# A change to a kernel

A Trainium2 kernel in Tile. Each change is traced through the code before it is run; then its result is given, and at the end why.

## The inputs

From the reference program:

~~~python
D_MODEL = 1024
BATCH = 1
SEQ = 1024
DEPTH = 1
MEM_LEN = 256
EPS = 1e-6
GLA_HEADS = 4
GLA_DK = 64
GLA_DV = 128
GLA_RANK = 16
GLA_TAU = 16.0
GLA_CHUNK = 64
SWA_HEADS = 8
SWA_KV_HEADS = 2
SWA_DH = 64
WINDOW = 128
REL_BUCKETS = 32
REL_MAX_DIST = 128
CROSS_HEADS = 4
CROSS_DH = D_MODEL // CROSS_HEADS
D_FF = 2816
CONV_WIDTH = 3
GLA_KW = GLA_HEADS * GLA_DK
GLA_VW = GLA_HEADS * GLA_DV
SWA_QW = SWA_HEADS * SWA_DH
SWA_KVW = SWA_KV_HEADS * SWA_DH
D_MIX = GLA_VW + SWA_QW
IN_SPLITS = (GLA_KW, GLA_KW, GLA_VW, GLA_VW, GLA_RANK, SWA_QW, SWA_KVW, SWA_KVW)
D_IN = 2320
kernel_name = "hybrid_gla_swa_parallel_heads"
_drawn_inputs = setup_inputs
def setup_inputs(seed: int = 0) -> dict:
    key = jax.random.key(seed)
    ks = jax.random.split(key, 24)
    f32 = jnp.float32
    def nrm(k, shape, scale):
        return jax.random.normal(k, shape, f32) * scale
    def gain(k, shape):
        return 1.0 + 0.02 * jax.random.normal(k, shape, f32)
    return {
        "x": nrm(ks[0], (BATCH, SEQ, D_MODEL), 1.0),
        "mem": nrm(ks[1], (BATCH, MEM_LEN, D_MODEL), 1.0),
        "norm_mix": gain(ks[2], (DEPTH, D_MODEL)),
        "w_in": nrm(ks[3], (DEPTH, D_MODEL, D_IN), D_MODEL ** -0.5),
        "w_alpha": nrm(ks[4], (DEPTH, GLA_RANK, GLA_KW), GLA_RANK ** -0.5),
        "b_alpha": nrm(ks[5], (DEPTH, GLA_KW), 0.1),
        "gla_gain": gain(ks[6], (DEPTH, GLA_DV)),
        "rel_bias": nrm(ks[7], (REL_BUCKETS, SWA_HEADS), 0.5),
        "sinks": nrm(ks[8], (DEPTH, SWA_HEADS), 0.5),
        "w_out": nrm(ks[9], (DEPTH, D_MIX, D_MODEL), D_MIX ** -0.5),
        "norm_cross": gain(ks[10], (DEPTH, D_MODEL)),
        "norm_mem": gain(ks[11], (DEPTH, D_MODEL)),
        "w_q_c": nrm(ks[12], (DEPTH, D_MODEL, D_MODEL), D_MODEL ** -0.5),
        "w_k_c": nrm(ks[13], (DEPTH, D_MODEL, D_MODEL), D_MODEL ** -0.5),
        "w_v_c": nrm(ks[14], (DEPTH, D_MODEL, D_MODEL), D_MODEL ** -0.5),
        "w_o_c": nrm(ks[15], (DEPTH, D_MODEL, D_MODEL), D_MODEL ** -0.5),
        "norm_ffn": gain(ks[16], (DEPTH, D_MODEL)),
        "w_up": nrm(ks[17], (DEPTH, D_MODEL, 2 * D_FF), D_MODEL ** -0.5),
        "conv_w": nrm(ks[18], (DEPTH, CONV_WIDTH, 2 * D_FF), CONV_WIDTH ** -0.5),
        "conv_b": nrm(ks[19], (DEPTH, 2 * D_FF), 0.01),
        "w_down": nrm(ks[20], (DEPTH, D_FF, D_MODEL), D_FF ** -0.5),
        "norm_final": gain(ks[21], (D_MODEL,)),
    }
def setup_inputs(seed=0):
    import zlib
    import numpy as np
    out = dict(_drawn_inputs(seed))
    spreads = {}
    factors = {'norm_mix': 3.032,
     'b_alpha': 2.792,
     'gla_gain': 6.208,
     'sinks': 28.939,
     'norm_cross': 8.0,
     'norm_mem': 8.0,
     'norm_ffn': 12.017,
     'conv_b': 24.029,
     'norm_final': 7.523}
    for name, (base, spread) in spreads.items():
        noise = np.random.default_rng([zlib.crc32(name.encode()), seed]).standard_normal(out[name].shape)
        drawn = base * np.exp(spread * noise) if base else spread * noise
        out[name] = __import__('jax').numpy.asarray(drawn.astype(out[name].dtype))
    for name, factor in factors.items():
        out[name] = (out[name] * factor).astype(out[name].dtype)
    return out
~~~

## The kernel

This version passes the check below. Parts that the changes do not touch are left out, as marked.

~~~python
import math
from contextlib import ExitStack, contextmanager
import numpy as np
import concourse.bass as bass
import concourse.tile as tile
from concourse import mybir
from concourse.masks import make_identity
F32 = mybir.dt.float32
F32R = mybir.dt.float32r
BF16 = mybir.dt.bfloat16
I32 = mybir.dt.int32
AF = mybir.ActivationFunctionType
# ... lines 13 to 15 left out
P = 128
T = 1024
D = 1024
NT = T // P
NK = D // P
MEM = 256
DFF = 2816
NJ = DFF // P
EPS = 1e-6
BUCKETS = 32
NREL = 383
# ... lines 27 to 33 stand in the diff
    m = np.zeros((BUCKETS + 1, NREL), np.float32)
    for i in range(NREL):
        n = 255 - i
        if not 0 <= n < 128:
            m[BUCKETS, i] = 1.0
# ... lines 39 to 44 left out
class Layer:
    def __init__(self, ctx, tc, a, out):
        self.tc, self.nc, self.a, self.out = tc, tc.nc, a, out
        e = ctx.enter_context
        self.const = e(tc.tile_pool(name="const", bufs=1))
# ... lines 50 to 56 left out
    def pool(self, name, side="left"):
        with self.tc.tile_pool(name=name, bufs=1, side=side, reuse_waits="tile") as p:
            yield lambda tag, shape=(P, T), dt=F32, bufs=1: p.tile(list(shape), dt, name=self.name(tag), tag=tag,
                                                                  bufs=bufs)
    def wslot(self, s, shape=(P, NK, P)):
        return self.wnew("w", shape, F32R, NW)
    def stage(self, shape=(P, NK, P)):
        return self.wnew("st", shape, F32, 3)
    def small(self, s, shape, dt=F32, bufs=3):
        return self.tiny.tile(list(shape), dt, name=self.name(s), tag=s, bufs=bufs)
    def bc_tile(self, s):
        return self.const.tile([P, T], F32, name=self.name(s), tag="bc", bufs=1)
    @contextmanager
    def banks(self, **roles):
        with self.tc.tile_pool(name=self.name("psum"), bufs=1, space=PSUM, reuse_waits="tile") as self.psum:
            self.roles = roles
            yield
    def bank(self, role):
        return self.psum.tile([P, 512], F32, name=self.name("ps" + role), tag=role, bufs=self.roles[role])
    def split(self, src, hi, lo, gain=None):
        nc = self.nc
        if gain is None:
            h = nc.scalar.copy(out=hi, in_=src)
            l = nc.vector.tensor_tensor(out=lo, in0=src, in1=hi.bitcast(F32), op=ALU.subtract)
        else:
            h = nc.scalar.mul(out=hi, in_=src, mul=gain)
# ... lines 83 to 101 stand in the diff
        mm(out, lhsT=lh, rhs=rl, start=False, stop=False)
        mm(out, lhsT=ll, rhs=rh, start=False, stop=stop)
    def proj_t(self, w, act, evac, order=range(NK), role="F"):
        hi, lo = w
        order = list(order)
        for h in range(2):
            ps = self.bank(role)
            for k in order:
                xh, xl = act(k, h)
                self.mm3(ps, hi[:, k], lo[:, k], xh, xl, k == order[0], k == order[-1])
            evac(slice(512 * h, 512 * h + 512), ps)
    @staticmethod
    def whole(tiles):
        return lambda k, h: tuple(t[:, 512 * h:512 * h + 512] for t in tiles[k])
    def rsqrt(self, dst, ssq, n, width):
        nc = self.nc
        for f in self.rsqrt_steps(dst, ssq, n, width):
            f()
    def rsqrt_steps(self, dst, ssq, n, width):
# ... lines 121 to 124 left out
        def guess():
            nc.vector.tensor_scalar(out=v, in0=ssq, scalar1=1.0 / n, scalar2=EPS, op0=ALU.mult, op1=ALU.add)
            nc.scalar.activation(out=t, in_=v, func=AF.Ln)
            nc.scalar.activation(out=y, in_=t, func=AF.Exp, scale=-0.5)
        def newton():
            nc.vector.tensor_tensor(out=t, in0=y, in1=y, op=ALU.mult)
            nc.vector.tensor_tensor(out=t, in0=t, in1=v, op=ALU.mult)
            nc.vector.tensor_scalar(out=t, in0=t, scalar1=-0.5, scalar2=1.5, op0=ALU.mult, op1=ALU.add)
            nc.vector.tensor_tensor(out=dst, in0=y, in1=t, op=ALU.mult)
        return guess, newton
    def sumsq(self, src, acc, n):
        junk = self.const.tile([P, T], BF16, name=self.name("junk"), tag="junk", bufs=1)
        self.nc.scalar.activation(out=junk[:, :n], in_=src, func=AF.Square, accum_out=acc)
    def broadcast_rows(self, cols, bc, halves=(0, 1), role="O"):
        nc = self.nc
        for h in halves:
            ps = self.bank(role)
            for i in range(4):
                nc.tensor.matmul(ps[:, i * P:(i + 1) * P], rhs=self.ident, start=True, stop=True,
                                 lhsT=cols[:, 4 * h + i:4 * h + i + 1].to_broadcast([P, P]))
            nc.scalar.copy(out=bc[:, 512 * h:512 * h + 512], in_=ps)
    def rstd_of_sum(self, sq):
        nc = self.nc
        ps = self.bank("O")
        for i in range(NT):
            nc.tensor.matmul(ps[:, i:i + 1], lhsT=sq[:, i * P:(i + 1) * P], rhs=self.ones[:, 0:1],
                             start=True, stop=True)
        r = self.small("rstd", [P, NT])
        self.rsqrt(r, ps[:, :NT], D, NT)
        return r
    def act_set(self, s, after):
        with self.tc.issue_after(after.ins):
            self.nc.scalar.preload_act_table_set(s)
    def constants(self):
        nc, a, const = self.nc, self.a, self.const
        nc.scalar.preload_act_table_set(EXP_LN)
        self.ident = const.tile([P, P], F32, name="ident")
        make_identity(nc, self.ident)
        self.ones = const.tile([P, P], F32, name="ones")
        nc.vector.memset(self.ones, 1.0)
        rows = [("norm_mix", a["norm_mix"], 8), ("norm_mem", a["norm_mem"], 8), ("norm_cross", a["norm_cross"], 8),
                ("norm_ffn", a["norm_ffn"], 8), ("gla_gain", a["gla_gain"], 1), ("conv_b", a["conv_b"], 44),
                ("cw0", a["conv_w"][:, 0], 44), ("cw1", a["conv_w"][:, 1], 44), ("cw2", a["conv_w"][:, 2], 44)]
        self.vec = const.tile([P, 2 * P], F32, name="vec")
# ... lines 169 to 180 stand in the diff
        nc.tensor.transpose(ps[:, :at], v[:at, :], self.ident[:at, :at])
        nc.vector.tensor_copy(out=self.vec[:, base:base + at], in_=ps[:, :at])
        self.vec_at += at
    def masks(self, keep):
        nc, const = self.nc, self.const
        self.mask_cum = keep("mask_cum", [P, P], F32)
        self.mask_rev = keep("mask_rev", [P, P], F32)
        self.mask_att = keep("mask_att", [P, P], I32)
        for m in (self.mask_cum, self.mask_rev):
            nc.gpsimd.memset(m, 1.0 / 16)
            nc.gpsimd.memset(m[0:64, 64:128], 0.0)
            nc.gpsimd.memset(m[64:128, 0:64], 0.0)
        nc.gpsimd.affine_select(out=self.mask_cum, in_=self.mask_cum, pattern=[[1, P]], compare_op=ALU.is_ge,
                                fill=0.0, base=0, channel_multiplier=-1)
# ... lines 195 to 200 stand in the diff
    def swa_bias(self, new):
        nc, a = self.nc, self.a
        oh = new("oh", [BUCKETS + 1, NREL])
        nc.sync.dma_start(out=oh, in_=a["onehot"])
        rel = self.small("rel", [BUCKETS + 1, 8], bufs=1)
        nc.vector.memset(rel[BUCKETS:BUCKETS + 1], NEG)
        nc.sync.dma_start(out=rel[:BUCKETS], in_=a["rel_bias"])
        ps = self.bank("O")
# ... lines 209 to 211 left out
        line = self.dram.tile([8, NREL], F32, name="line")
        nc.gpsimd.dma_start(out=line, in_=sb)
        skew = self.dram.tile([8, P * NREL], F32, name="skew")
        for g in range(2):
            hs = slice(4 * g, 4 * g + 4)
            nc.sync.dma_start(out=skew[hs].rearrange("h (q i) -> h q i", i=NREL),
                              in_=line[hs].unsqueeze(1).to_broadcast([4, P, NREL]))
        src = skew[:, 127:127 + P * (NREL - 1)].rearrange("h (q i) -> q h i", i=NREL - 1)
        self.bias = [new("bias", [P, 4, 256], bufs=2) for _ in range(2)]
        for g in range(2):
            nc.sync.dma_start(out=self.bias[g], in_=src[:, 4 * g:4 * g + 4, 0:256])
        srow = self.small("srow", [1, 8], bufs=1)
        nc.sync.dma_start(out=srow, in_=a["sinks"])
        ps = self.bank("O")
# ... lines 226 to 232 left out
        nc.vector.tensor_scalar(out=self.nsink, in0=self.sink, scalar1=-1.0, scalar2=None, op0=ALU.mult)
    def memory(self, new):
        nc, a = self.nc, self.a
        rows = []
        for i in range(2):
            t = self.stage((P, T))
            nc.sync.dma_start(out=t, in_=a["mem"][0, i * P:(i + 1) * P, :])
            rows.append(t)
        ssq = self.small("mssq", [P, 2], bufs=1)
        r = self.small("mrs", [P, 2], bufs=1)
        for i in range(2):
            self.sumsq(rows[i], ssq[:, i:i + 1], T)
# ... lines 245 to 252 stand in the diff
                for i in range(2):
                    nc.tensor.transpose(ps[:, (2 * q + i) * P:(2 * q + i + 1) * P],
                                        rows[i][:, (k + q) * P:(k + q + 1) * P], self.ident)
            for q in range(2):
                self.split(ps[:, q * MEM:(q + 1) * MEM], mh[k + q], ml[k + q], self.v("norm_mem", k + q))
        self.k_d = self.dram.tile([4, P, T], F32, name="k_d")
        self.v_d = self.dram.tile([4, P, T], F32, name="v_d")
        def save(src, d, part):
            t = new("la", [P, 2, MEM], F32R, 4)
            self.split(src, t[:, 0], t[:, 1])
            dst = d.rearrange("p (s x m) -> p s x m", s=2, x=2)[:, :, part]
            nc.gpsimd.dma_start(out=dst, in_=t.bitcast(F32))
        yield
        wv = a["w_v_c"][0].rearrange("(kt p) c -> p kt c", p=P)
        for c in range(0, 4, 2):
# ... lines 268 to 276 stand in the diff
                    for i in range(2):
                        for q in range(2):
                            save(ps[i][:, q * MEM:(q + 1) * MEM], self.v_d[c + q], i)
                yield
        for h in range(4):
            for d in range(2):
                ps = self.bank("O")[:, :MEM]
                wh, wl = self.load_cols(a["w_k_c"][0], (2 * h + d) * P)
                for k in range(NK):
                    self.mm3(ps, wh[:, k], wl[:, k], mh[k], ml[k], k == 0, k == NK - 1)
                save(ps, self.k_d[h], d)
                yield
    def load_x(self, keep, new, rows):
        for i in rows:
# ... lines 291 to 332 stand in the diff
        w = self.a["w_in"][0].rearrange("(kt p) c -> p kt c", p=P)
        hs, ls = [], []
        for g in range(ks.start, ks.stop, step):
            m = min(step, ks.stop - g)
            pieces, at = [], 0
# ... lines 338 to 350 stand in the diff
        evac(i, ps)
    def rows_a(self, keep, new):
        nc = self.nc
        self.ga = keep("ga", [P, NT, 16])
        self.sv = new("sv", [P, NT, P])
        self.gva = keep("gva", [P, NT, P])
        def evac(i, ps):
            r = self.rstd[:, i:i + 1]
            nc.scalar.mul(out=self.ga[:, i], in_=ps[:, 0:16], mul=r)
# ... lines 360 to 383 stand in the diff
        with self.tc.issue_after(after.ins):
            for t in self.gr:
                last = self.nc.scalar.activation(out=t, in_=t, func=AF.Silu)
        self.act_set(EXP_LN, last)
    def cols_in(self, t, w, scale):
        for _ in self.cols_parts(t, w, scale):
            pass
        return t
    def cols_parts(self, t, w, scale):
        hi, lo = w
        for h in range(2):
            sl = slice(512 * h, 512 * h + 512)
            ps = self.bank("F")
            for k in range(NK):
                xh, xl = self.xact(k, h)
                self.mm3(ps, hi[:, k], lo[:, k], xh, xl, k == 0, k == NK - 1)
            self.nc.vector.scalar_tensor_tensor(out=t[:, sl], in0=ps, scalar=scale, in1=self.rstd_bc[:, sl],
                                                op0=ALU.mult, op1=ALU.mult)
            yield
    def cols_gla(self, keep):
        w = self.a["w_in"][0]
        self.gk, self.gq, self.gr = [], [], []
        for tiles, tag, c0, n, scale in ((self.gr, "gr", 1024, 4, 1.0), (self.gk, "gk", 256, 2, 1.0),
                                         (self.gq, "gq", 0, 2, 0.125)):
# ... lines 408 to 423 stand in the diff
        nc.scalar.dma_start(out=wal[:16], in_=a["w_alpha"][0])
        nc.scalar.dma_start(out=wal[16:17], in_=a["b_alpha"])
        at = new("att", [17, T])
        nc.vector.memset(at, 1.0)
        for h in range(2):
            ps = self.bank("S")
            for i in range(4):
                nc.tensor.transpose(ps[:16, i * P:(i + 1) * P], self.ga[:, 4 * h + i], self.ident)
            nc.vector.tensor_copy(out=at[:16, 512 * h:512 * h + 512], in_=ps[:16])
        self.la = []
        for g in range(NT // 2):
            ps = self.bank("S")
            for i in range(2):
                nc.tensor.matmul(ps[:, 256 * i:256 * i + 256], lhsT=at[:, (2 * g + i) * P:(2 * g + i + 1) * P],
# ... lines 438 to 441 left out
            nc.scalar.activation(out=e, in_=e, func=AF.Exp, scale=-1.0)
# ... lines 443 to 445 left out
            self.la.append(la)
    def gla_decays(self, new):
        nc = self.nc
        self.ke = []
        for g in range(NT // 2):
            pg = self.bank("S")
# ... lines 452 to 457 left out
            pk = self.bank("S")
            for i in range(2):
                for t in range(2):
                    c = 256 * i + P * t
                    nc.tensor.transpose(pk[:, c:c + P], self.gk[t][:, (2 * g + i) * P:(2 * g + i + 1) * P], self.ident)
            nc.vector.tensor_tensor(out=kf, in0=pk, in1=kf, op=ALU.mult)
            self.ke.append(ke)
        self.dec = new("dec", [P, 2, 16])
        for h in range(2):
            sl = slice(512 * h, 512 * h + 512)
            for t in range(2):
                ps = self.bank("S")
# ... lines 470 to 472 left out
                                     rhs=self.mask_cum, start=True, stop=True)
                eb, en = new("eb", [P, 512], bufs=2), new("eb", [P, 512], bufs=2)
                nc.scalar.activation(out=eb, in_=ps, func=AF.Exp)
                nc.scalar.activation(out=en, in_=ps, func=AF.Exp, scale=-1.0)
                nc.vector.tensor_copy(out=self.dec[:, t, 8 * h:8 * h + 8],
# ... lines 478 to 484 stand in the diff
        self.att2 = new("att", [P, 2, 4, P])
# ... lines 486 to 498 stand in the diff
                    self.gla_output(i - 2, o, new)
                for _ in range(late):
                    next(memory)
                po = self.gla_products(i, states)
                if i + 2 < NT:
                    states = self.gla_states(i + 2, states[4], new)
                    self.gla_attention(i + 2)
                o = self.gla_norm(po, new)
            for _ in memory:
                pass
            self.gla_output(NT - 2, o, new)
        for u in range(2):
            for h in range(2):
                hi, lo = self.og[u][h]
                for t in range(2):
                    self.mix[2 * u + t, h] = (hi[:, t], lo[:, t])
    def gla_states(self, i, state, new):
        nc = self.nc
        ps = [self.bank("S").rearrange("p (q t v) -> p q t v", q=2, t=2) for _ in range(2)]
# ... lines 518 to 525 left out
        for n in range(4):
            nxt = new("S", [P, 2, P], bufs=5)
            for t in range(2):
                nc.vector.scalar_tensor_tensor(out=nxt[:, t], in0=state[:, t],
                                               scalar=self.dec[:, t, 2 * i + n:2 * i + n + 1],
                                               in1=ps[n % 2][:, n // 2, t], op0=ALU.mult, op1=ALU.add)
            state = nxt
            states.append(nxt)
        return states
    def gla_attention(self, i):
        nc = self.nc
        pa = [self.bank("S").rearrange("p (n i) -> p n i", n=4) for _ in range(2)]
        for q in range(2):
            tk = slice((i + q) * P, (i + q + 1) * P)
            for h in range(4):
                t, p = h // 2, h % 2
                pr = slice(64 * p, 64 * p + 64)
                nc.tensor.matmul(pa[p][:, 2 * q + t], lhsT=self.gk[t][pr, tk], rhs=self.gq[t][pr, tk],
                                 start=True, stop=True)
        mask = self.mask_att.unsqueeze(1).to_broadcast([P, 4, P])
        for p in range(2):
            nc.vector.copy_predicated(out=self.att2[:, p], mask=mask, data=pa[p])
    def gla_products(self, i, states):
        mm = self.nc.tensor.matmul
        po = [self.bank("F").rearrange("p (n v) -> p n v", n=4) for _ in range(2)]
        for q in range(2):
            for t in range(2):
                for p in range(2):
                    first = q == t == 0
                    mm(po[p][:, 2 * q + t], lhsT=self.att2[:, p, 2 * q + t], rhs=self.gla_v(i + q, 2 * t + p),
                       start=first, stop=False, skip_group_check=not first)
        for q in range(2):
            for t in range(2):
                for c, p in ((0, 0), (1, 1), (0, 1), (1, 0)):
                    pr = slice(64 * p, 64 * p + 64)
                    c0 = (i + q) * P + 64 * c
                    mm(po[p][64 * c:64 * c + 64, 2 * q + t], lhsT=self.gq[t][pr, c0:c0 + 64],
                       rhs=states[2 * q + c][pr, t], start=False, stop=True, skip_group_check=q + t > 0)
        return po
    def gla_norm(self, po, new):
        nc = self.nc
        ssq = self.small("gssq", [P, 8])
        for p in range(2):
            sq = new("lse", [P, 512], bufs=2).rearrange("p (n v) -> p n v", n=4)
            nc.scalar.activation(out=sq, in_=po[p], func=AF.Square)
            nc.vector.tensor_reduce(out=ssq[:, 4 * p:4 * p + 4], in_=sq, axis=mybir.AxisListType.X, op=ALU.add)
        r = self.small("grs", [P, 8])
        self.rsqrt(r, ssq, P, 8)
        o = [new("o", [P, 4, P], bufs=2) for _ in range(2)]
# ... lines 575 to 578 left out
    def gla_output(self, i, o, new):
        nc = self.nc
        tk = slice(i * P, (i + 2) * P)
        sl = slice((i % 4) * P, (i % 4 + 2) * P)
        for u in range(2):
# ... lines 584 to 591 left out
            hi, lo = self.og[u][i // 4]
            self.split(gated, hi[:, :, sl], lo[:, :, sl])
    def swa(self, new, fill):
        nc = self.nc
        self.ow_d = self.dram.tile([2, 2, 2, P, T], F32, name="ow_d")
        with self.tc.manual_schedule(engines={mybir.EngineType.PE}):
            probs, last = self.swa_softmax(0, new)
            for b in range(NT):
# ... lines 600 to 603 left out
                pts = self.swa_transposed(b, done, new)
# ... lines 605 to 616 left out
        ps = [[self.bank("S").rearrange("p (t k) -> p t k", t=2) for _ in range(2)] for _ in range(2)]
# ... lines 618 to 651 left out
    def swa_transposed(self, b, probs, new):
        nc = self.nc
        out = []
        for j in range(self.swa_keys(b)[1] // P):
            for g in range(2):
# ... lines 657 to 660 left out
                pts = new("pts", [P, 512], bufs=9)
# ... lines 662 to 664 left out
    def swa_values(self, b, pts, new):
# ... lines 666 to 675 left out
        for s, t in enumerate(ow):
            for u in range(2):
                dst = self.ow_d[s, u, b // 4].rearrange("p (t q) -> p t q", t=2)[:, :, (b % 4) * P:(b % 4 + 1) * P]
                src = t[:, 256 * u:256 * u + 256].bitcast(F32).rearrange("p (t q) -> p t q", t=2)
                nc.gpsimd.dma_start(out=dst, in_=src)
    def swa_mix(self):
        for h in range(2):
            for u in range(2):
                hi, lo = (self.xnew("x", [P, 2, 512], F32R, 16) for _ in range(2))
# ... lines 685 to 688 left out
    def mix_out(self, new, hcnew):
# ... lines 690 to 694 left out
        for j in range(NK):
            c = slice(j * P, (j + 1) * P)
            pieces = [(lambda t: t[:, 0:4], w[0:512, c].rearrange("(kt p) c -> p kt c", p=P))]
# ... lines 698 to 702 left out
            def evac(sl, ps, j=j):
                res = new("res", [P, 512], bufs=3)
                nc.sync.dma_start(out=res, in_=self.xt_d[j, :, sl])
                hi, lo = self.hc[j // 2][sl.start // 512]
# ... lines 707 to 719 left out
    def add_residual(self, ps, res, ss, first, hi, lo, gain, new):
# ... lines 721 to 726 left out
        else:
            sq = new("sq", [P, 512], bufs=2)
            nc.scalar.activation(out=sq, in_=res, func=AF.Square)
            nc.vector.tensor_tensor(out=ss, in0=ss, in1=sq, op=ALU.add)
    def cross(self, new, cpnew, o8):
# ... lines 732 to 738 left out
        for h in range(4):
# ... lines 740 to 744 left out
            for d in range(2):
                def evac(sl, ps, d=d):
# ... lines 747 to 749 left out
            for n in range(2):
                pth, ptl = new("pt", [P, 2, 512], F32R, 4), new("pt", [P, 2, 512], F32R, 4)
                for g in range(2 * n, 2 * n + 2):
                    ps = self.bank("S").rearrange("p (i k) -> p i k", i=2)
                    for i in range(2):
                        tk = slice((2 * g + i) * P, (2 * g + i + 1) * P)
# ... lines 756 to 763 left out
                    for i in range(2):
                        nc.scalar.activation(out=pr[:, i], in_=ps[:, i], func=AF.Exp, bias=mx[:, i:i + 1],
                                             scale=rs[:, 2 * g + i:2 * g + i + 1], accum_out=den[:, i:i + 1])
# ... lines 767 to 774 left out
                    sl = slice(256 * (g % 2), 256 * (g % 2) + 256)
# ... lines 776 to 783 left out
    def cross_out(self, new, sqnew, o8, hcnew):
        nc, a = self.nc, self.a
        sp = []
        for t, (tag, bufs) in zip(self.oc, [("q", 8)] * 4 + [("kv", 4)] * 2 + [("pt", 4)] * 2):
            hi, lo = new(tag, dt=F32R, bufs=bufs), new(tag, dt=F32R, bufs=bufs)
# ... lines 789 to 814 left out
    def ffn_norm(self, anew):
        self.ab = {}
        for h, kh in ((1, 0), (1, 1), (0, 0), (0, 1)):
            sl = slice(512 * h, 512 * h + 512)
# ... lines 819 to 841 left out
    def ffn_split_sums(self, hcnew, which):
        for n, half in which:
            parts = [self.act_part(hcnew, half) for _ in range(2)]
            dst = [(t[0][:, q], t[1][:, q]) for t in parts for q in range(2)]
# ... lines 846 to 850 left out
    def up_plain(self, w, new):
        act = self.paired(self.u)
        us = [new("uy", bufs=4) for _ in range(2)]
        for h in range(2):
            for (wh, wl), u, role in zip(w, us, "FS"):
# ... lines 856 to 858 left out
                sl = slice(512 * h, 512 * h + 512)
                self.nc.vector.tensor_tensor(out=u[:, sl], in0=ps, in1=self.bc[:, sl], op=ALU.mult)
        return us
    def up_weights(self, j, wnew):
        nc = self.nc
        tt = nc.vector.tensor_tensor
        src = self.a["w_up"][0].rearrange("(kt p) c -> p kt c", p=P)
# ... lines 866 to 868 left out
        def parts(t, slot):
            hi, lo = slot(), slot()
# ... lines 871 to 882 left out
    def up_winograd(self, j, weights, new, xnew):
# ... lines 884 to 894 left out
        p1, p6, p5 = (self.bank("FS"[j % 2]) for _ in range(3))
        t0, t1s = slice(0, 512), slice(512, 1024)
        product(p1, b11, self.ab[0, 0], True)
        nc.scalar.copy(out=v1, in_=p1)
# ... lines 899 to 901 left out
        nc.scalar.copy(out=ug[:, t0], in_=p1)
# ... lines 903 to 927 left out
    def down_loads(self, pre, hcnew):
        nc, n = self.nc, NJ // 2
        slots = iter([lambda: pre("pre", [P, 2, 512], F32, 6)] * 6 + [lambda: hcnew("act0", [P, 2, 512], F32, 8)] * 8 +
                     [lambda: hcnew("act1", [P, 2, 512], F32, 8)] * 8 +
                     [lambda: self.dnew("res", [P, 2, 512], F32, 17)] * 17)
        a = {(h, kh): [None] * n for h in range(2) for kh in range(2)}
        b = {(kh, c): [None] * n for kh in range(2) for c in range(2)}
        def fetch(x, key, k, tile, count):
            x[key][k:k + count] = [tile[:, q] for q in range(count)]
            if x is a:
                src = self.g_d[n * key[1] + k:n * key[1] + k + count, :, 512 * key[0]:512 * key[0] + 512]
                src = src.rearrange("k p t -> p k t")
            else:
                src = self.a["w_down"][0, (n * key[0] + k) * P:(n * key[0] + k + count) * P,
# ... lines 942 to 956 left out
    def ffn_down(self, pre, hcnew):
        nc, n = self.nc, NJ // 2
        tt = nc.vector.tensor_tensor
        sub, add, mult = ALU.subtract, ALU.add, ALU.mult
# ... lines 961 to 972 left out
        def product(ps, left, right, first, before=(), later=(), ops=(), tail=1):
            def step(i, k, g, w):
                tk = slice(i * P, (i + 1) * P)
# ... lines 976 to 1014 left out
        def row_factors(t, count):
            ssq, r = self.small("fssq", [P, 4])[:, :count], self.small("frs", [P, 4])[:, :count]
            guess, newton = self.rsqrt_steps(r, ssq, D, count)
            def first():
                tt(out=ssq, in0=acc[:, t:t + count, 0], in1=acc[:, t:t + count, 1], op=add)
                guess()
            return r, [first, newton]
        def finish(t, r, done, dc, todo, tc):
            def f():
                nc.scalar.mul(out=done, in_=done, mul=r)
                nc.sync.dma_start(out=self.out[0, t * P:(t + 1) * P, 512 * dc:512 * dc + 512], in_=done)
                sl = slice(512 * tc, 512 * tc + 512)
                nc.vector.scalar_tensor_tensor(out=todo, in0=todo, scalar=r, in1=nfin[:, sl], op0=mult, op1=mult)
                nc.scalar.dma_start(out=self.out[0, t * P:(t + 1) * P, sl], in_=todo)
            return f
        def take(gen, count):
            for _ in range(count):
                next(gen, None)
# ... lines 1033 to 1040 left out
        yield
        nc.sync.dma_start(out=nfin, in_=self.a["norm_final"].rearrange("(o d) -> o d", o=1).to_broadcast([P, D]))
# ... lines 1043 to 1049 left out
        x = [self.bank(r) for r in "TOFS"]
        c11 = [self.dnew("c11", [P, 512], F32, 4) for _ in range(4)]
        c12 = [self.dnew("c12", [P, 512], F32, 4) for _ in range(4)]
# ... lines 1053 to 1055 left out
        y = [self.bank(r) for r in "FSFS"]
# ... lines 1057 to 1063 left out
        def s1(k):
            comb(a21[k], a21[k], a22[k], add)
            comb(a11[k], a21[k], a11[k], sub)
            return a21[k]
        def c11_done(i, ps):
            nc.scalar.copy(out=c12[i], in_=ps)
            half_row(c12[i], c11[i], i, 0)()
        done = [lambda i=i, ps=y[i]: nc.scalar.copy(out=c12[i], in_=ps) for i in range(4)]
        late = [half_row(c12[i], c11[i], i, 0) for i in range(4)]
        y = [self.bank(r) for r in "FSFS"]
# ... lines 1074 to 1078 left out
        product(x, lambda k: a11[k], t2, False, later=late+[gain(c11[i], 0) for i in range(4)])
# ... lines 1080 to 1082 left out
        before = [snapshot(x[i], c22[i], 4 + i, 1) for i in range(4)]
# ... lines 1084 to 1099 left out
            r, steps = row_factors(i, 1)
            for f in steps:
                f()
            finish(i, r, c11[i], 0, c12[i], 1)()
    def run(self):
# ... lines 1105 to 1130 stand in the diff
            o8 = o8s.enter_context(self.pool("o8"))
# ... lines 1132 to 1138 stand in the diff
                with self.pool("sq") as sqnew:
                    self.cross_out(new, sqnew, o8, hcnew)
            pres = ExitStack()
            with self.pool("a", "right") as anew, self.pool("u", "right") as new, \
                    self.pool("wx", "right") as wnew:
                with o8s:
                    self.bc = self.bc_tile("rbf")
                    self.broadcast_rows(self.rf, self.bc, role="T")
                    us = self.up_plain(self.plain_weights(0), new)
                    self.ffn_norm(anew)
                    for j in range(1, NPLAIN):
                        weights = self.plain_weights(j)
# ... lines 1151 to 1153 left out
                        us = self.up_plain(weights, new)
                    self.ffn_split_sums(hcnew, ((2, 0), (1, 0)))
                    weights = self.up_weights(NPLAIN, wnew)
                    self.ffn_split_sums(hcnew, ((3, 1), (4, 1)))
                    silu = self.ffn_up(NPLAIN - 1, us, new)
                pre = pres.enter_context(self.pool("pre"))
                with self.pool("xy") as xnew:
                    for j in range(NPLAIN, NJ):
                        if j > NPLAIN:
                            weights = self.up_weights(j, wnew)
                        us = self.up_winograd(j, weights, new, xnew)
                        if j == NJ - 1:
                            down = self.ffn_down(pre, hcnew)
                            next(down)
                        silu = self.ffn_up(j, us, new)
            self.act_set(EXP_LN, silu)
            with wstack, hcs, pres, self.pool("res") as self.dnew:
                list(down)
_INS = ["x", "mem", "norm_mix", "w_in", "w_alpha", "b_alpha", "gla_gain", "rel_bias", "sinks", "w_out",
        "norm_cross", "norm_mem", "w_q_c", "w_k_c", "w_v_c", "w_o_c", "norm_ffn", "w_up", "conv_w", "conv_b",
        "w_down", "norm_final"]
def build(shapes):
# ... lines 1176 to 1178 left out
    out = nc.dram_tensor("out_0_dram", (1, T, D), F32, kind="ExternalOutput").ap()
    with tile.TileContext(nc) as tc, ExitStack() as ctx:
        Layer(ctx, tc, a, out).run()
    return nc
def kernel(**inputs):
    from concourse.bass_utils import run_bass_kernel_spmd
    arrays = {n: np.ascontiguousarray(inputs[n]) for n in _INS}
    arrays["onehot"] = rel_onehot()
    nc = build({n: v.shape for n, v in arrays.items()})
    r = run_bass_kernel_spmd(nc, [{f"in_{n}_dram": v for n, v in arrays.items()}], core_ids=[0])
    return r.results[0]["out_0_dram"]
~~~

## The check

Each version is built for the chip and then run in the instruction-level simulator with its race detector on. The run must end, and the outputs must be finite and agree with the reference within bounds. A version can fail by a data race, a semaphore race, a deadlock, NaN or inf, wrong values, a read of memory that it has not written, or a refusal by the build. The simulator fills memory that was never written with NaN and refuses most reads of bytes that still belong to an earlier tile. Tile gives a tile its slot at its first write; tiles of one tag take their slots in the order in which the code first writes them, while other ready work may be reordered; a deadlock over slots is found when the kernel is built.

## Change 1, to the kernel above

~~~diff
--- before.py
+++ after.py
@@ -27,7 +27,6 @@
 NW = 6
 NPLAIN = 3
 AHEAD = 2
-GROUPS = (1, 1, 2, 2, 2)
 EXP_LN = "natural_log_exp_and_others"
 NEG = -1e30
 def rel_onehot():
@@ -83,19 +82,22 @@
             l = nc.vector.scalar_tensor_tensor(out=lo, in0=src, scalar=gain, in1=hi.bitcast(F32),
                                                op0=ALU.mult, op1=ALU.subtract)
         return h, l
-    def load(self, pieces, shape=(P, NK, P), alloc=None, parts=1):
+    def load(self, pieces, shape=(P, NK, P), alloc=None, parts=1, gains=None):
         st = self.stage(shape)
         for dst, src in pieces:
             self.nc.sync.dma_start(out=dst(st), in_=src)
+        if gains is not None:
+            self.nc.vector.tensor_tensor(out=st, in0=st, in1=gains.unsqueeze(2).to_broadcast(list(shape)),
+                                         op=ALU.mult)
         alloc = alloc or self.wslot
         hi, lo = alloc("wh", shape), alloc("wl", shape)
         n = shape[1] // parts
         for c in range(0, shape[1], n):
             self.split(st[:, c:c + n], hi[:, c:c + n], lo[:, c:c + n])
         return hi, lo
-    def load_cols(self, w, c0):
+    def load_cols(self, w, c0, gains=None):
         src = w.rearrange("(kt p) c -> p kt c", p=P)[:, :, c0:c0 + P]
-        return self.load([(lambda t: t, src)])
+        return self.load([(lambda t: t, src)], gains=gains)
     def mm3(self, out, lh, ll, rh, rl, start, stop):
         mm = self.nc.tensor.matmul
         mm(out, lhsT=lh, rhs=rh, start=start, stop=False)
@@ -169,12 +171,12 @@
         self.col = {}
         self.vec_rows = rows
         self.vec_at = 0
-    def vectors(self, group, new):
+    def vectors(self, group, new, queue):
         nc, base = self.nc, self.vec_at
         v = new("vrows", [P, P], bufs=2)
         at = 0
         for nm, src, n in group:
-            nc.gpsimd.dma_start(out=v[at:at + n, :], in_=src.rearrange("o (n p) -> (o n) p", p=P))
+            queue.dma_start(out=v[at:at + n, :], in_=src.rearrange("o (n p) -> (o n) p", p=P))
             self.col[nm] = base + at
             at += n
         ps = self.bank("O")
@@ -195,6 +197,9 @@
         nc.gpsimd.affine_select(out=self.mask_rev, in_=self.mask_rev, pattern=[[-1, P]], compare_op=ALU.is_gt,
                                 fill=0.0, base=0, channel_multiplier=1)
         nc.vector.tensor_scalar(out=self.mask_att, in0=self.mask_cum, scalar1=16.0, scalar2=None, op0=ALU.mult)
+    def mix_gains(self, k, n):
+        c = self.col["norm_mix"] + k
+        return self.vec[:, c:c + n]
     def v(self, nm, i=0):
         c = self.col[nm] + i
         return self.vec[:, c:c + 1]
@@ -245,8 +250,8 @@
         self.rsqrt(r, ssq, D, 2)
         for i in range(2):
             nc.scalar.mul(out=rows[i], in_=rows[i], mul=r[:, i:i + 1])
-        parts = [[new("wg", [P, 3, MEM], F32R, 8) for _ in range(3)] for _ in range(2)]
-        mh, ml = ([p[k // 3][:, k % 3] for k in range(NK)] for p in parts)
+        parts = [[new("wg", [P, 3, MEM], F32R, 8) for _ in range(2)] for _ in range(3)]
+        mh, ml = ([parts[k // 3][s][:, k % 3] for k in range(NK)] for s in range(2))
         for k in range(0, NK, 2):
             ps = self.bank("O")
             for q in range(2):
@@ -268,9 +273,9 @@
             ps = [self.bank("O") for _ in range(2)]
             for k in range(0, NK, 2):
                 wh, wl = self.load([(lambda t: t, wv[:, k:k + 2, 256 * c:256 * c + 512])], (P, 2, 512))
-                for q in range(2):
-                    for i in range(2):
-                        tk = slice(i * P, (i + 1) * P)
+                for i in range(2):
+                    tk = slice(i * P, (i + 1) * P)
+                    for q in range(2):
                         self.mm3(ps[i], mh[k + q][:, tk], ml[k + q][:, tk], wh[:, q], wl[:, q], k + q == 0,
                                  k + q == NK - 1)
                 if k == NK - 2:
@@ -291,42 +296,34 @@
             t = keep("gr", (P, T), bufs=4) if i < 4 else new("prob", (P, T), bufs=4)
             self.nc.sync.dma_start(out=t, in_=self.a["x"][0, i * P:(i + 1) * P, :])
             self.xr.append(t)
-    def prepare_x(self, new):
+    def prepare_x(self):
         nc = self.nc
         ssq = self.small("ssq", [P, NT], bufs=1)
         self.rstd = self.const.tile([P, NT], F32, name="rstd_x")
         self.rstd_bc = self.bc_tile("rbx")
+        xh, xl = (self.xnew("x" + s, (P, NK, T), F32R) for s in "hl")
+        self.x = [(xh[:, k], xl[:, k]) for k in range(NK)]
+        self.xact = self.whole(self.x)
+        for i in range(NT):
+            tk = slice(i * P, (i + 1) * P)
+            for k in range(0, NK, 4):
+                ps = self.bank("S").rearrange("p (k t) -> p k t", k=4)
+                for q in range(4):
+                    nc.tensor.transpose(ps[:, q], self.xr[i][:, (k + q) * P:(k + q + 1) * P], self.ident)
+                h, l = self.split(ps, xh[:, k:k + 4, tk], xl[:, k:k + 4, tk])
+            with self.tc.issue_after(h.ins), self.tc.issue_after(l.ins):
+                self.sumsq(self.xr[i], ssq[:, i:i + 1], T)
+                if i % 2:
+                    self.rsqrt(self.rstd[:, i - 1:i + 1], ssq[:, i - 1:i + 1], D, 2)
+            yield
+    def save_x(self, new):
         self.xt_d = self.dram.tile([NK, P, T], F32, name="xt_d")
-        self.x = [(self.xnew("x", dt=F32R, bufs=16), self.xnew("x", dt=F32R, bufs=16)) for _ in range(NK)]
-        self.xact = self.whole(self.x)
-        self.x_copies = []
-        at = 0
-        for n in GROUPS:
-            sl = slice(at * P, (at + n) * P)
-            m = 4 // n
-            for k in range(0, NK, m):
-                ps = self.bank("S")
-                for q in range(m):
-                    for i in range(n):
-                        c = (q * n + i) * P
-                        nc.tensor.transpose(ps[:, c:c + P], self.xr[at + i][:, (k + q) * P:(k + q + 1) * P], self.ident)
-                xt = new("pts", [P, 512], bufs=9)
-                copy = nc.scalar.copy if k // m % 2 else nc.vector.tensor_copy
-                self.x_copies.append(copy(out=xt, in_=ps))
-                nc.gpsimd.dma_start(out=self.xt_d[k:k + m, :, sl].rearrange("k p t -> p k t"),
-                                    in_=xt.rearrange("p (k t) -> p k t", k=m))
-                for q in range(m):
-                    hi, lo = self.x[k + q]
-                    h, l = self.split(xt[:, q * n * P:(q + 1) * n * P], hi[:, sl], lo[:, sl],
-                                      self.v("norm_mix", k + q))
-            with self.tc.issue_after(h.ins), self.tc.issue_after(l.ins):
-                for i in range(at, at + n):
-                    self.sumsq(self.xr[i], ssq[:, i:i + 1], T)
-                self.rsqrt(self.rstd[:, at:at + n], ssq[:, at:at + n], D, n)
-            yield range(at, at + n)
-            at += n
-            if at % 4 == 0:
-                self.broadcast_rows(self.rstd, self.rstd_bc, [at // 4 - 1])
+        for k, (hi, lo) in enumerate(self.x):
+            for h in range(2):
+                sl = slice(512 * h, 512 * h + 512)
+                t = new("pts", [P, 512], bufs=9)
+                self.nc.vector.tensor_tensor(out=t, in0=hi[:, sl].bitcast(F32), in1=lo[:, sl].bitcast(F32), op=ALU.add)
+                self.nc.gpsimd.dma_start(out=self.xt_d[k, :, sl], in_=t)
     def row_weights(self, cols, ks=range(NK), alloc=None):
         n = sum(m for _, m in cols)
         step = 4096 // (4 * n)
@@ -338,13 +335,13 @@
             for c0, c in cols:
                 pieces.append((lambda t, at=at, c=c: t[:, :, at:at + c], w[:, g:g + m, c0:c0 + c]))
                 at += c
-            h, l = self.load(pieces, (P, m, n), alloc)
+            h, l = self.load(pieces, (P, m, n), alloc, gains=self.mix_gains(g, m))
             hs += [h[:, q] for q in range(m)]
             ls += [l[:, q] for q in range(m)]
         return n, hs, ls
-    def row_tile(self, i, weights, evac):
+    def row_tile(self, i, weights, evac, role="F"):
         n, hs, ls = weights
-        ps = self.bank("F")
+        ps = self.bank(role)
         tk = slice(i * P, (i + 1) * P)
         for k, (xh, xl) in enumerate(self.x):
             self.mm3(ps[:, :n], xh[:, tk], xl[:, tk], hs[k], ls[k], k == 0, k == NK - 1)
@@ -360,24 +357,23 @@
             for d, c in ((self.sv, 16), (self.gva, 144)):
                 nc.vector.tensor_scalar(out=d[:, i], in0=ps[:, c:c + P], scalar1=r, scalar2=None, op0=ALU.mult)
         self.xr = []
-        self.load_x(keep, new, range(1))
-        groups = self.prepare_x(new)
-        group = next(groups)
-        with self.tc.issue_after(self.x_copies[0].ins), self.tc.issue_after(self.x_copies[1].ins):
-            weights = self.row_weights([(1536, 16), (2192, 128), (512, 128)])
-        self.load_x(keep, new, range(1, NT))
-        while group:
-            for i in group:
-                self.row_tile(i, weights, evac)
-            group = next(groups, None)
-    def rows_b(self, new, first):
+        weights = self.row_weights([(1536, 16), (2192, 128), (512, 128)])
+        self.load_x(keep, new, range(NT))
+        tiles = self.prepare_x()
+        with self.tc.manual_schedule(engines={mybir.EngineType.PE}):
+            next(tiles)
+            for i in range(NT):
+                if i < NT - 1:
+                    next(tiles)
+                self.row_tile(i, weights, evac, "FO"[i % 2])
+        self.broadcast_rows(self.rstd, self.rstd_bc)
+    def rows_b(self, new, weights):
         self.gvb = [new("gvb", [P, 2, 384], bufs=4) for _ in range(NT // 2)]
         def evac(i, ps):
             self.nc.vector.tensor_scalar(out=self.gvb[i // 2][:, i % 2], in0=ps[:, :384],
                                          scalar1=self.rstd[:, i:i + 1], scalar2=None, op0=ALU.mult)
-        n, hs, ls = self.row_weights([(640, 384)], range(4, NK), lambda s, sh: new("wg", sh, F32R, 8))
         for i in range(NT):
-            self.row_tile(i, (n, first[1] + hs, first[2] + ls), evac)
+            self.row_tile(i, weights, evac)
     def gla_v(self, i, h):
         return self.gva[:, i] if h == 0 else self.gvb[i // 2][:, i % 2, P * (h - 1):P * h]
     def gate_silu(self, after):
@@ -408,16 +404,16 @@
             for t in range(n):
                 dst = keep(tag, bufs=n)
                 tiles.append(dst)
-                yield from self.cols_parts(dst, self.load_cols(w, c0 + P * t), scale)
+                yield from self.cols_parts(dst, self.load_cols(w, c0 + P * t, self.mix_gains(0, NK)), scale)
     def cols_swa(self, new):
         w = self.a["w_in"][0]
-        self.sk = self.cols_in(new("sk"), self.load_cols(w, 2064), 1.0)
+        self.sk = self.cols_in(new("sk"), self.load_cols(w, 2064, self.mix_gains(0, NK)), 1.0)
         self.sq = []
         wr = w.rearrange("(kt p) c -> p kt c", p=P)
         for t in range(4):
             pieces = [(lambda s, g=g: s[:, :, 64 * g:64 * g + 64],
                        wr[:, :, 1552 + 256 * g + 64 * t:1552 + 256 * g + 64 * t + 64]) for g in range(2)]
-            self.sq.append(self.cols_in(new("sq", bufs=4), self.load(pieces), 0.125))
+            self.sq.append(self.cols_in(new("sq", bufs=4), self.load(pieces, gains=self.mix_gains(0, NK)), 0.125))
     def gla_gates(self, new):
         nc, a = self.nc, self.a
         wal = new("wal", [17, 256])
@@ -478,7 +474,7 @@
                                       in_=eb.rearrange("p (n c) -> p n c", c=64)[:, :, 63])
                 nc.vector.tensor_tensor(out=self.gq[t][:, sl], in0=self.gq[t][:, sl], in1=eb, op=ALU.mult)
                 nc.vector.tensor_tensor(out=self.gk[t][:, sl], in0=self.gk[t][:, sl], in1=en, op=ALU.mult)
-    def gla(self, new):
+    def gla(self, new, memory):
         nc = self.nc
         self.og = [[tuple(self.xnew("x", [P, 2, 512], F32R, 16) for _ in range(2)) for _ in range(2)]
                    for _ in range(2)]
@@ -486,13 +482,11 @@
         nc.vector.memset(self.att2, 0.0)
         state = new("S", [P, 2, P], bufs=5)
         nc.vector.memset(state, 0.0)
-        memory = self.memory(new)
-        next(memory)
         with self.tc.manual_schedule(engines={mybir.EngineType.PE}):
             states = self.gla_states(0, state, new)
             self.gla_attention(0)
             o = None
-            for i, (early, late) in zip(range(0, NT, 2), ((2, 0), (2, 2), (2, 2), (2, 1))):
+            for i, (early, late) in zip(range(0, NT, 2), ((2, 0), (2, 2), (2, 2), (2, 2))):
                 for _ in range(early):
                     next(memory)
                 if i:
@@ -1105,26 +1099,34 @@
         self.mix = {}
         wstack, psums = ExitStack(), ExitStack()
         self.wnew = wstack.enter_context(self.pool("wpool", "right"))
-        with self.pool("xpool", "right") as self.xnew:
+        xs = ExitStack()
+        with xs:
+            self.xnew = xs.enter_context(self.pool("xpool", "right"))
             with self.pool("keep") as keep:
-                with self.pool("p1") as new, self.banks(F=3, S=4, O=1):
-                    self.constants()
-                    self.vectors(self.vec_rows[:1], new)
+                psums.enter_context(self.banks(F=2, S=4, O=2))
+                self.constants()
+                with self.pool("p1") as new:
+                    self.vectors(self.vec_rows[:1], new, self.nc.scalar)
+                    self.masks(keep)
                     self.rows_a(keep, new)
-                    self.vectors(self.vec_rows[1:7], new)
-                    self.vectors(self.vec_rows[7:], new)
-                    self.masks(keep)
+                    self.vectors(self.vec_rows[1:7], new, self.nc.gpsimd)
+                    self.vectors(self.vec_rows[7:], new, self.nc.gpsimd)
                     self.swa_bias(new)
                     self.cols_swa(new)
+                    self.save_x(new)
                     self.gate_silu(self.swa(new, self.cols_gla(keep)))
                     first = self.row_weights([(640, 384)], range(4))
-                with self.pool("p2") as new, self.banks(F=2, S=4, O=2):
+                with self.pool("p2") as new:
                     self.gla_gates(new)
                     self.gla_decays(new)
-                    self.rows_b(new, first)
-                    self.gla(new)
+                    n, hs, ls = self.row_weights([(640, 384)], range(4, NK), lambda s, sh: new("wg", sh, F32R, 8))
+                    memory = self.memory(new)
+                    next(memory)
+                    self.rows_b(new, (n, first[1] + hs, first[2] + ls))
+                    xs.close()
+                    self.xnew = xs.enter_context(self.pool("mix", "right"))
+                    self.gla(new, memory)
                     self.swa_mix()
-            psums.enter_context(self.banks(F=3, S=3, T=1, O=1))
             hcs, o8s = ExitStack(), ExitStack()
             hcs.enter_context(self.pool("shift"))("shift", [P, 296])
             hcnew = hcs.enter_context(self.pool("hc"))
@@ -1132,7 +1134,8 @@
             with self.pool("p3") as new:
                 self.mix_out(new, hcnew)
         self.g_d = self.dram.tile([NJ, P, T], F32, name="g_d")
-        with psums:
+        psums.close()
+        with self.banks(F=3, S=3, T=1, O=1):
             with self.pool("p4", "right") as new:
                 with self.pool("cp") as cpnew:
                     self.cross(new, cpnew, o8)
~~~

### Trace

1. The hunks, in order.
- `GROUPS` is dropped.
- `load` and `load_cols` take `gains` and multiply the `st` tile in place on VectorE.
- `vectors` takes a DMA queue.
- `mix_gains` slices `self.vec`.
- `memory` regroups its six `wg` tiles, and the value loop swaps `i` and `q`.
- `prepare_x` now uses two tiles, `xh` and `xl`, of [128, 8, 1024], unscaled. `save_x` writes `xt_d` as hi+lo through `pts`.
- `row_weights` passes gains, and `row_tile` takes a role.
- `rows_a` loads weights first, runs under a manual PE order, and broadcasts at the end.
- `rows_b` receives its weights. The column loads get gains.
- `gla` takes `memory` as an argument, and its last `late` goes from 1 to 2.
- `run` opens one PSUM set F=2, S=4, O=2 through `mix_out`, closes `xpool` early, opens `mix`, and calls memory's first part before `rows_b`.

2. Gains. For the first `row_weights`, n=16+128+128=272 and step=4096//1088=3, so groups are m=3, 3, 2 from g=0, 3, 6. `mix_gains(g, m)` gives [128, m], which broadcasts to [128, m, 272], the stage's shape. For 384 columns the step is 2, at g=0, 2 and then 4, 6. The column loads use [128, 8] broadcast to [128, 8, 128]. Who writes `vec[:, 0:8]`? `self.vectors(self.vec_rows[:1], new, self.nc.scalar)` stands before `rows_a`; `self.col["norm_mix"]` is 0 and at=8. Both inputs of the multiply are full-partition fp32 in SBUF, which is legal.

3. Is the gain applied exactly once everywhere? X is now split by `self.split(ps, ...)` with no gain. The matmul readers of x are `row_tile` and `cols_parts`. Their weights come from `row_weights` (gained), `cols_gla` (gained), `sk` (gained) and the four `sq` loads (gained). Memory's loads of `w_v_c` and `w_k_c` pass no gains and read `mh`, which still gets `self.v("norm_mem", k + q)`; those columns come from the second `vectors` call in p1. Once each.

4. `prepare_x`, trip 0: two S banks, k=0 and 4, each with four 128-column transposes of `xr[0]`, which exactly fill 512 columns. The split writes `xh[:, k:k+4, tk]`, shape [128, 4, 128], the same as `ps`. `self.x[k]` is `xh[:, k]`, [128, 1024], so `xact` and `row_tile` slice it as before. All eight trips together write all 1024 tokens before `cols_swa`. GpSimd touches no PSUM here.

5. Is `rstd` ready at each evacuation? The call before the loop runs tile 0. At i=0 the second call runs tile 1 and `rsqrt` writes columns 0:2; row tile 0 reads column 0. At i=1 tile 2 is prepared; row tile 1 reads column 1. At i=2 tile 3 writes 2:4. At i=6 tile 7 writes 6:8. At i=7 no call is made and column 7 is there. `broadcast_rows` then reads all eight.

6. Could the fixed PE order wait on itself? The order is T0, T1, R0, T2, R1, ..., T7, R6, R7. R0's evacuation needs T1's row statistic, and that needs only ScalarE and VectorE after T1's splits. T needs two of four S banks. R alternates F and O, two slots each, so R4 reuses R0's F slot after its evacuation. The row weights take 3×2=6 `w` slots with NW=6, written before any row tile needs them, and their `vec` transpose precedes the manual region. No cycle.

7. `load_x` takes four `gr` and four `prob` slots at once. `cols_gla` later takes `gr` again, after the transposes and sumsq released them; no xr reader comes after that.

8. `save_x`: for k=0..7 and h=0, 1 it adds hi and lo into a `pts` tile and stores `xt_d[k, :, sl]`. `mix_out` reads `self.xt_d[j, :, sl]`, with the same [feature, token] layout; the residual must be raw x, and hi+lo is raw x up to the rounding of lo. All 16 pieces are stored, before `xs.close()`. Nine `pts` slots rotate, freed by the DMA. Tile orders the DRAM tile's write and read.

9. The `wg` tag, 8 slots. The row weights for k=4..7 take 2 groups × 2 = 4 tiles. Memory takes 6. That is 10, and the last two are first written before `rows_b` in code order. Is this a deadlock? First writes come as hi4, lo4, hi6, lo6, then `parts[0]` hi, lo (k=0), `parts[1]` hi, lo (k=3), then `parts[2]` hi, lo (k=6). The first eight fit. The k=6 split waits for hi4 and lo4, whose last readers are the `rows_b` matmuls. Do those depend on anything behind the k=6 split? They read x, `first` (four `w` slots), the `wg` weights and the F banks; their evacuation writes `gvb` from `rstd`. Memory's first part uses O banks only and no `w` slot, and the k=6 transposes themselves do not wait for `wg`. This stretch is outside any manual order, so ready `rows_b` work passes the waiting split. The new grouping `parts[k // 3][s]` lists the tiles in this order; both late tiles are on k=6, 7 with the old grouping too. The wait is released by `self.rows_b(new, ...)`, whose PE work also precedes the manual region in `gla`.

10. Size of `wg`: (2, 384) and (3, 256) both give 768 fp32, 3072 bytes. Stage: two row loads and then two memory rows over three slots; the first two are freed by splits that do not wait on memory.

11. Memory yields: one, then 2×4 for values and 4×2 for keys, 16 after the first. `gla` takes 2+0, 2+2, 2+2, 2+2 = 14, and `for _ in memory` takes the rest; no `next` runs dry. `gla_output` calls fall after 4, 8 and 12 yields, so the value loop's two O banks are closed at 4 and 8. The extra late yield is a key trip that holds one O bank only inside itself.

12. Value loop swap: for ps[0], q=0 then q=1; start at k+q==0, stop at 7. Each bank still begins with its start matmul and receives the same terms.

13. Pools. `xpool` holds 2×32 KiB = 64 KiB, as 16×4 KiB did. `mix` takes the same right-side place above `wpool` after close: `og` needs 8 tiles and `swa_mix` 8, which is 16. Every x reader (`rows_a`, `cols_swa`, `save_x`, `cols_gla`, `rows_b`) precedes `xs.close()`. The ExitStack is re-entered after close, and `with xs` closes `mix` at its end.

14. PSUM: 2+4+2=8 banks, then `psums.close()` and 3+3+1+1=8. Roles for `mix_out`: its bank calls are left out, so a T call there cannot be excluded; printed T uses stand in later code. `swa` now has F=2 and O=2 rather than 3 and 1; `cols_parts` holds one F at a time, and the other bank calls of `swa` are partly left out.

15. `masks(keep)` earlier reads nothing new, and its three tiles are kept until `gla`. `constants` uses only the const pool.

16. Weighing: no printed line gives a wrong value or a cycle. The riskiest new access is the k=6 write into a `wg` slot still held by the weights of `rows_b`; it closes because `rows_b` needs nothing from that write and is free to go ahead. The residual doubt is the hidden bank roles in `swa` and `mix_out`. The forecast is a pass.

Verdict before the run: it passes the check (chance of passing: 80 in 100).

### Result

The version passed the check. It also gave the right result on a Trainium2 chip.

## Why change 1 passed

A near version deadlocked:

~~~text
DeadlockException: Deadlock detected!
Tile psF457_2507 (needed by I-2508, InstMatmult from kernel.py::103) is waiting for a slot of tag 'F' of pool 'psum1' (bufs=2); all of that tag's slots are held by psF455_2455, psF456_2481.
Tile wg453_2451 (needed by I-2453, InstTensorCopy from kernel.py::78) is waiting for a slot of tag 'wg' of pool 'p2' (bufs=8); all of that tag's slots are held by wg435_2393, wg436_2394, wg437_2395, wg438_2396, wg439_2397, wg440_2398, wg450_2444, wg451_2445.
[cut]
~~~

From that version to this one:

~~~diff
--- before.py
+++ after.py
@@ -368,12 +368,11 @@
                 self.row_tile(i, weights, evac, "FO"[i % 2])
         self.broadcast_rows(self.rstd, self.rstd_bc)
-    def rows_b(self, new, first):
+    def rows_b(self, new, weights):
         self.gvb = [new("gvb", [P, 2, 384], bufs=4) for _ in range(NT // 2)]
         def evac(i, ps):
             self.nc.vector.tensor_scalar(out=self.gvb[i // 2][:, i % 2], in0=ps[:, :384],
                                          scalar1=self.rstd[:, i:i + 1], scalar2=None, op0=ALU.mult)
-        n, hs, ls = self.row_weights([(640, 384)], range(4, NK), lambda s, sh: new("wg", sh, F32R, 8))
         for i in range(NT):
-            self.row_tile(i, (n, first[1] + hs, first[2] + ls), evac)
+            self.row_tile(i, weights, evac)
     def gla_v(self, i, h):
         return self.gva[:, i] if h == 0 else self.gvb[i // 2][:, i % 2, P * (h - 1):P * h]
@@ -1121,7 +1120,8 @@
                     self.gla_gates(new)
                     self.gla_decays(new)
+                    n, hs, ls = self.row_weights([(640, 384)], range(4, NK), lambda s, sh: new("wg", sh, F32R, 8))
                     memory = self.memory(new)
                     next(memory)
-                    self.rows_b(new, first)
+                    self.rows_b(new, (n, first[1] + hs, first[2] + ls))
                     xs.close()
                     self.xnew = xs.enter_context(self.pool("mix", "right"))
~~~

The place that could most easily break is tag `wg`, with 8 slots for 10 tiles: 4 for row weights k=4..7 and 6 for `parts` in `memory`. Here `row_weights([(640, 384)], range(4, NK), ...)` runs before `self.memory(new)`. The first eight first writes fit, and only `parts[2]` (k=6, 7) waits. Its slots are released by the `rows_b` matmuls, which need nothing from `parts[2]`.

The near version called `next(memory)` first and loaded the row weights inside `rows_b`. Its message fits: `wg435` to `wg440`, likely the six `parts` tiles, and `wg450`, `wg451`, likely hi and lo for k=4, hold all eight slots. `wg453`, likely hi for k=6, waits in a tensor copy, which is the `nc.scalar.copy` of `split`. The memory tiles are read until the last key trip in `gla`. That trip stands in the manual PE order behind `gla_products`, whose `gla_v` reads `gvb`, which `rows_b` writes. Row tiles 0 and 1 likely hold both F banks unfinished, so `psF457` waits too.

The deciding rule, from the account of Tile under "The check" and from the message: a tile takes its slot at its first write, tiles of one tag in code order, and the wait must end without work behind it. The near version got no program; this version also ran right on the chip.

The trace in hindsight. The forecast was right. Step 9 decided it: it counted 4 + 6 = 10 tiles against 8 slots, saw that only the k=6 pair waits, and closed the wait with `rows_b`. Step 11's count holds: 16 trips after the first yield, 14 taken in the loop, 2 left for `for _ in memory`. Steps 14 and 16 rested on left-out bank calls in `swa` and `mix_out`; the pass settles that doubt for the build and the run. Step 9 did not try the reverse order of loading, the one that deadlocked.

To carry over. When two groups of tiles share a tag with fewer slots than their sum, check which group is first written first: the tiles that must wait should wait on readers that need nothing from them, and not on readers held in a manual engine order behind work that needs them.
